# A change to a kernel

A Trainium2 kernel in Tile. Each change is traced through the code before it is run; then its result is given, and at the end why.

## The inputs

From the reference program:

~~~python
D_MODEL = 2048
BATCH = 1
SEQ = 512
DEPTH = 1
DEC_BATCH = 1
DEC_SEQ = 256
PAST_LEN = 128
SSM_WIDTH = 1024
SSM_GROUP = 16
SSM_GROUPS = SSM_WIDTH // SSM_GROUP
SSM_STATE = 64
ATT_HEADS = 4
ATT_HEAD_DIM = 128
ATT_V_DIM = 2 * ATT_HEAD_DIM
ATT_QK_WIDTH = ATT_HEADS * 2 * ATT_HEAD_DIM
ATT_WIDTH = ATT_HEADS * ATT_V_DIM
Q_BLOCK = 128
NUM_BUCKETS = 32
MAX_DISTANCE = 128
PLE_DIM = 256
IN_WIDTH = 2 * SSM_WIDTH + 2 * ATT_QK_WIDTH + 2 * ATT_WIDTH + 2 * D_MODEL
EPS = 1e-6
kernel_name = "hybrid_s5_diffattn_encoder"
_first_inputs = setup_inputs
_narrow_inputs = setup_inputs
~~~

The reference program's inputs, by name, type and shape:

~~~text
x_prompt: float32 [1, 512, 2048]
x_sample: float32 [1, 256, 2048]
p_prompt: float32 [1, 1, 512, 256]
p_sample: float32 [1, 1, 256, 256]
rel_bias: float32 [32, 4]
norm_g: float32 [1, 2048]
w_in: float32 [1, 2048, 10240]
ssm_lambda_re: float32 [1, 2, 64, 64]
ssm_lambda_im: float32 [1, 2, 64, 64]
ssm_log_dt: float32 [1, 2, 64]
ssm_b_re: float32 [1, 2, 64, 64, 16]
ssm_b_im: float32 [1, 2, 64, 64, 16]
ssm_c_re: float32 [1, 2, 64, 16, 64]
ssm_c_im: float32 [1, 2, 64, 16, 64]
ssm_d: float32 [1, 1024]
glu_w: float32 [1, 1024, 1024]
glu_b: float32 [1, 1024]
lam_q1: float32 [1, 128]
lam_k1: float32 [1, 128]
lam_q2: float32 [1, 128]
lam_k2: float32 [1, 128]
subln_g: float32 [1, 256]
w_branch_s: float32 [1, 1024, 2048]
w_branch_a: float32 [1, 1024, 2048]
w_out: float32 [1, 2048, 2048]
ple_norm_g: float32 [1, 2048]
ple_gate_w: float32 [1, 2048, 2048]
ple_proj_w: float32 [1, 256, 2048]
final_g: float32 [2048]
~~~

## The kernel

This version passes the check below. Parts that the changes do not touch are left out, as marked.

~~~python
from collections import deque
from contextlib import ExitStack
import numpy as np
import concourse.bass as bass
from concourse import mybir
F32 = mybir.dt.float32
F32R = mybir.dt.float32r
I32 = mybir.dt.int32
AF = mybir.ActivationFunctionType
ALU = mybir.AluOpType
T = 768
NT = 6
HT = 384
D = 2048
EPS = 1e-6
G = 64
LA = 4
SEQS = ((0, 64), (64, 32))
class Lane:
    def __init__(self):
        self.q = deque()
    def add(self, gen):
        self.q.append(gen)
    def adv(self, part):
        while self.q:
            try:
                next(self.q[0])
                return
            except StopIteration:
                self.q.popleft()
                if part == "P":
                    return
def build(tc, d, dbg=None):
    nc = tc.nc
    es = ExitStack()
    with es:
        es.enter_context(tc.manual_schedule())
        _build(tc, nc, d, es, dbg)
def _build(tc, nc, d, es, dbg):
    SB = dict(reuse_waits="tile")
    cp = es.enter_context(tc.tile_pool(name="const", bufs=1, side="right"))
    wp = es.enter_context(tc.tile_pool(name="wst", bufs=3, side="right"))
    ar = es.enter_context(tc.tile_pool(name="arena", bufs=1, side="right"))
    stp = es.enter_context(tc.tile_pool(name="stage", bufs=3, side="right"))
    sm = es.enter_context(tc.tile_pool(name="small", bufs=4, side="right"))
    ps = es.enter_context(tc.tile_pool(name="ps", bufs=1, space=bass.MemoryType.PSUM))
    dr = es.enter_context(tc.tile_pool(name="dr", bufs=1, space=bass.MemoryType.DRAM))
    def act(out, in_, func=AF.Copy, **kw):
        return nc.scalar.activation(out=out, in_=in_, func=func, **kw)
    def tt(out, a, b, op):
        return nc.vector.tensor_tensor(out=out, in0=a, in1=b, op=op)
    def ts(out, a, s1, s2=None, op0=ALU.mult, op1=None):
        if op1 is None:
            return nc.vector.tensor_scalar(out=out, in0=a, scalar1=s1, scalar2=None, op0=op0)
        return nc.vector.tensor_scalar(out=out, in0=a, scalar1=s1, scalar2=s2, op0=op0, op1=op1)
    def stt(out, a, s, b, op0, op1):
        return nc.vector.scalar_tensor_tensor(out=out, in0=a, scalar=s, in1=b, op0=op0, op1=op1)
    def mm(out, lhsT, rhs, start, stop, **kw):
        return nc.tensor.matmul(out, lhsT, rhs, start=start, stop=stop, **kw)
    def bank(i, name):
        return ps.tile([128, 512], F32, tag=f"b{i}", name=name)
    def dma(out, in_):
        return nc.sync.dma_start(out=out, in_=in_)
    M, A_, S_ = ALU.mult, ALU.add, ALU.subtract
    def split(h, l, x):
        act(h, x)
        tt(l, x, h.bitcast(F32), S_)
    lanes = []
    slot = [0]
    pend = []
    def later(fn, n=1):
        pend.append((slot[0] + n, fn))
    def slot_e():
        slot[0] += 1
        due = [f for s, f in pend if s <= slot[0]]
        pend[:] = [(s, f) for s, f in pend if s > slot[0]]
        for f in due:
            f()
        for ln in lanes:
            ln.adv("E")
    def slot_p():
        for ln in lanes:
            ln.adv("P")
    def flush():
        for _, f in pend:
            f()
        pend.clear()
    def cload(name, shape, eng=None):
        t = cp.tile(list(shape), F32, name="c_" + name)
        nc.scalar.dma_start(out=t, in_=d[name])
        return t
# ... lines 92 to 99 left out
    mhalf = cp.tile([128, NT], F32, name="mhalf")
    nc.vector.memset(mhalf, -0.5)
    def rsqrt_mean(out, ss, n):
        m = sm.tile(list(ss.shape), F32, tag="rsm", name="rsm")
        ts(m, ss, 1.0 / n, EPS, M, A_)
        nc.gpsimd.tensor_tensor(out=out, in0=m, in1=mhalf[:, :ss.shape[1]], op=ALU.pow)
    def dram(name, shape):
        return dr.tile(list(shape), F32, name="d_" + name)
    dsx = dram("sx", (1024, T))
    dsz = dram("sz", (1024, T))
# ... lines 110 to 112 left out
    dyr = dram("yr", (1024, T))
    dy = dram("y", (1024, T))
    dysz = dram("ysz", (1024, T))
# ... lines 116 to 121 left out
    def next_banks(n):
        r = [(rot[0] + i) % rot[1] for i in range(n)]
        rot[0] = (rot[0] + n) % rot[1]
        return r
    pieces = []
    raws, halves = {}, {}
    def wload(j):
        if j < len(pieces):
            blk, pi = pieces[j]
            r = wp.tile([128, 1024], F32, tag="raw", name=f"raw{j}")
            dma(r, blk.pieces[pi])
            raws[j] = r
    def wsplit(j):
        if j < len(pieces):
            r = raws.pop(j)
            h = wp.tile([128, 1024], F32R, tag="wh", name=f"wh{j}")
            l = wp.tile([128, 1024], F32R, tag="wl", name=f"wl{j}")
            split(h, l, r)
            halves[j] = (h, l)
    HALVES = ((0, HT), (HT, T))
    def diag(items, *stages):
        for i in range(len(items) + len(stages) - 1):
            for k, f in enumerate(stages):
                if 0 <= i - k < len(items):
                    f(*items[i - k])
    class Feat:
        def __init__(self, wname, blk, K, xs, evac, rngs=HALVES, pre=None, post=None):
            n = K // 8
            self.pieces = [d[wname][blk * n + i] for i in range(n)]
            self.K, self.xs, self.evac, self.rngs = K, xs, evac, rngs
            self.pre, self.post, self.wait = pre, post, 0
        def begin(self):
            self.acc = [bank(b, "acc")[:, :r[1] - r[0]] for b, r in zip(next_banks(len(self.rngs)), self.rngs)]
        def mms(self, pi, sub, wh, wl):
            xh, xl = self.xs
            for kk in range(4 * sub, 4 * sub + 4):
                k = pi * 8 + kk
                w = slice(kk * 128, kk * 128 + 128)
                for i, (ww, xx) in enumerate(((wl, xh), (wh, xl), (wh, xh))):
                    for acc, (lo, hi) in zip(self.acc, self.rngs):
                        mm(acc, ww[:, w], xx[k][:, lo:hi], start=(k == 0 and i == 0),
                           stop=(k == self.K - 1 and i == 2))
        def end(self):
            self.evac([(slice(*r), a) for a, r in zip(self.acc, self.rngs)])
    class Proj:
        def __init__(self, wname, i, xs, evac):
            self.pieces = [d[wname][i]]
            self.i, self.xs, self.evac = i, xs, evac
            self.pre = self.post = None
            self.wait = 0
        def begin(self):
            pass
        def mms(self, pi, sub, wh, wl):
            xh, xl = self.xs
            for b in (2 * sub, 2 * sub + 1):
                acc = [bank(i, "acc") for i in next_banks(2)]
                for k in range(2):
                    w = slice((2 * b + k) * 128, (2 * b + k + 1) * 128)
                    for i, (ww, xx) in enumerate(((wl, xh), (wh, xl), (wh, xh))):
                        for a, (lo, hi) in zip(acc, HALVES):
                            mm(a[:, :HT], ww[:, w], xx[k][:, lo:hi], start=(k == 0 and i == 0),
                               stop=(k == 1 and i == 2))
                self.evac(4 * self.i + b, acc)
        def end(self):
            pass
    class Tok:
        def __init__(self, wname, first, xs, evac):
            self.pieces = [d[wname][first + i] for i in range(4)]
            self.xs, self.evac = xs, evac
            self.pre = self.post = None
            self.wait = 0
        def begin(self):
            bks = [bank(b, "acc") for b in next_banks(3)]
            self.acc = [bks[i // 2][:, i % 2 * 256:i % 2 * 256 + 256] for i in range(NT)]
        def mms(self, pi, sub, wh, wl):
            xh, xl = self.xs
            for kk in (2 * sub, 2 * sub + 1):
                k = pi * 4 + kk
                w = slice(kk * 256, kk * 256 + 256)
                for t in range(NT):
                    tk = slice(t * 128, (t + 1) * 128)
                    for i, (xx, ww) in enumerate(((xh, wl), (xl, wh), (xh, wh))):
                        mm(self.acc[t], xx[k][:, tk], ww[:, w], start=(k == 0 and i == 0 and t % 2 == 0),
                           stop=(k == 15 and i == 2), skip_group_check=True)
        def end(self):
            self.evac(list(enumerate(self.acc)))
    def slot_tile(tag, dt=F32R):
        return ar.tile([128, T], dt, tag=tag, name=tag)
    blocks = []
    stage = {}
    def stg():
        return stp.tile([128, T], F32, tag="s", name="stg")
    R = cp.tile([128, T], F32, name="R")
    ones = cp.tile([128, 128], F32, name="ones")
    nc.vector.memset(ones, 1.0)
    def token_scale(acc, rs, pes_tag):
        yield
# ... lines 219 to 222 left out
        rsqrt_mean(rs, sp[:, 0:2 * NT].rearrange("p (t x) -> p t x", x=2)[:, :, 0], D)
        rb = stg()
        for t in range(NT):
            ts(rb[:, t * 128:(t + 1) * 128], ones, rs[:, t:t + 1])
        yield
        rp = [bank(4, "rps"), bank(5, "rps")]
        for t in range(NT):
            nc.tensor.transpose(rp[t // 3][:, t % 3 * 128:t % 3 * 128 + 128], rb[:, t * 128:(t + 1) * 128], ident)
        yield
        act(R[:, :HT], rp[0][:, :HT])
        nc.vector.tensor_copy(out=R[:, HT:], in_=rp[1][:, :HT])
        yield
        yield
    hh = [slot_tile(f"a{k}") for k in range(16)]
    hl = [slot_tile(f"a{16 + k}") for k in range(16)]
    rs_x = cp.tile([128, NT], F32, name="rs_x")
    ax_es = ExitStack()
    ax = ax_es.enter_context(tc.tile_pool(name="ax", bufs=1, side="left", **SB))
    praw = [ax.tile([128, T], F32, name=f"praw{k}") for k in range(2)]
    ph = [ax.tile([128, T], F32R, name=f"ph{k}") for k in range(2)]
    pl = [ax.tile([128, T], F32R, name=f"pl{k}") for k in range(2)]
    xraw = {}
    def x_load(i):
        if i < 8:
            xraw[i] = ax.tile([128, 2, T], F32, tag="xr", name="xr", bufs=4)
            dma(xraw[i], d["xT"][:, 2 * i:2 * i + 2])
    def x_gen():
        sqs = []
        accs = [ax.tile([128, T], F32, name=f"sqa{i}") for i in range(2)]
        def add(k, sq):
            e = nc.vector if k % 2 else nc.gpsimd
            a = accs[k % 2]
            if k < 2:
                e.tensor_copy(out=a, in_=sq)
            else:
                e.tensor_tensor(out=a, in0=a, in1=sq, op=A_)
        for s in range(10):
            if s < 8:
                for i in range(2):
                    k = 2 * s + i
                    x = xraw[s][:, i]
                    act(hh[k], x, AF.Copy, scale=norm_g[:, k:k + 1])
                    stt(hl[k], x, norm_g[:, k:k + 1], hh[k].bitcast(F32), M, S_)
            if s > 0:
                for k, sq in sqs:
                    add(k, sq)
                sqs = []
            if 0 < s < 9:
                for i in range(2):
                    k = 2 * s - 2 + i
                    sq = ax.tile([128, T], F32, tag="sq", name="sq", bufs=3)
                    act(sq, xraw[s - 1][:, i], AF.Square)
                    sqs.append((k, sq))
                x_load(s + 3)
# ... lines 277 to 281 left out
    def ev_pp(b, acc):
        s = ax.tile([128, T], F32, tag="pps", name="pps", bufs=4)
        act(s[:, :HT], acc[0][:, :HT])
        nc.vector.tensor_copy(out=s[:, HT:], in_=acc[1][:, :HT])
        later(lambda: dma(dpp[b * 128:(b + 1) * 128, :], s))
    for i in range(4):
        blocks.append(Proj("ple_p", i, (ph, pl), ev_pp))
    end_p = len(blocks)
    def ev_sx(b):
        def f(it):
            st = stg()
            o = st.rearrange("p (s k) -> p k s", s=8)
            v = lambda a: a.rearrange("p (k s) -> p k s", s=8)
            diag(it, lambda r, acc: tt(o[:, r.start // 8:r.stop // 8], v(acc), v(R[:, r]), M))
            later(lambda: dma(dsx[b * 128:(b + 1) * 128, :], st))
        return f
    def ev_silu(dst, b):
        def f(it):
            st = stg()
            diag(it, lambda r, acc: tt(st[:, r], acc, R[:, r], M),
                 lambda r, acc: act(acc, st[:, r], AF.Sigmoid),
                 lambda r, acc: tt(st[:, r], st[:, r], acc, M))
            later(lambda: dma(dst[b * 128:(b + 1) * 128, :], st))
        return f
    def ev_gate(dst, b, raw=False):
        def f(it):
            st = stg()
            fs = [lambda r, acc: tt(st[:, r], acc, R[:, r], M)]
            if not raw:
                fs.append(lambda r, acc: act(st[:, r], st[:, r], AF.Sigmoid))
            diag(it, *fs)
            later(lambda: dma(dst[b * 128:(b + 1) * 128, :], st))
        return f
    SX, SZ, Q_, K_, AZ, GS, GA = 0, 8, 16, 24, 32, 40, 56
    RAW = 4
    hx = (hh, hl)
    for b in range(8):
        blocks.append(Feat("w_in", SX + b, 16, hx, ev_sx(b),
                           post=(lambda: later(lambda: done.add("sx"), 2)) if b == 7 else None))
    blocks[-8].wait = 2
    for b in range(8):
        blocks.append(Feat("w_in", SZ + b, 16, hx, ev_silu(dsz, b),
                           post=(lambda: later(lambda: done.add("sz"), 2)) if b == 7 else None))
    for b in range(8):
        blocks.append(Feat("w_in", AZ + b, 16, hx, ev_silu(daz, b)))
    for b in range(16):
        blocks.append(Feat("w_in", GS + b, 16, hx, ev_gate(dgs, b)))
    for b in range(16 - RAW):
        blocks.append(Feat("w_in", GA + b, 16, hx, ev_gate(dga, b)))
    end_b1 = len(blocks)
    s5c = {}
    def s5_params(sp):
        pes = ExitStack()
        pp = pes.enter_context(tc.tile_pool(name="prep", bufs=1, side="left", **SB))
        F = [128, G]
        def t_(name, shape=F, dt=F32):
            return pp.tile(list(shape), dt, name="p_" + name)
        lre, lim, ldt = t_("lre"), t_("lim"), t_("ldt")
        for t, n in ((ldt, "ldt"), (lre, "lre"), (lim, "lim")):
            dma(t, d[n])
        oh = t_("oh", (32, 1024))
        dma(oh, d["onehot"])
        rb = t_("rb", (32, 4, 128))
        dma(rb, d["relb"])
        yield
        yield
        def dve_exp(out, x):
            xc, n, r, p, m = (t_(k + out.tensor.name) for k in ("xc", "en", "er", "ep", "em"))
            ts(xc, x, -87.0, 88.0, ALU.max, ALU.min)
            ts(n, xc, 1.4426950408889634, 12582912.0, M, A_)
            ts(n, n, -12582912.0, None, A_)
            stt(r, n, -0.693359375, xc, M, A_)
            stt(r, n, 2.12194440e-4, r, M, A_)
            cs = [1.9875691500e-4, 1.3981999507e-3, 8.3334519073e-3, 4.1665795894e-2,
                  1.6666665459e-1, 5.0000001201e-1]
            ts(p, r, cs[0], cs[1], M, A_)
            for c in cs[2:]:
                tt(p, p, r, M)
                ts(p, p, c, None, A_)
            tt(p, p, r, M)
            tt(p, p, r, M)
            tt(p, p, r, A_)
            ts(p, p, 1.0, None, A_)
            ts(n, n, 12582912.0 + 127.0, None, A_)
            e = t_("ee" + out.tensor.name, F, I32)
            nc.vector.tensor_scalar(out=e, in0=n.bitcast(I32), scalar1=23, scalar2=None, op0=ALU.logical_shift_left)
            tt(out, p, e.bitcast(F32), M)
            ts(m, x, -87.0, None, ALU.is_ge)
            tt(out, out, m, M)
        dt, mag, th, tmp = t_("dt"), t_("mag"), t_("th"), t_("tmp")
# ... lines 372 to 379 left out
        n, r, rh, sn, hs = t_("n"), t_("r"), t_("rh"), t_("sn"), t_("hs")
        ts(n, th, 0.15915494309189535, 12582912.0, M, A_)
        ts(n, n, -12582912.0, None, A_)
        rest = 2 * np.pi
        src = th
        for i in range(4):
            if i < 3:
                e = np.floor(np.log2(rest)) - 7
                c = float(np.floor(rest / 2.0 ** e) * 2.0 ** e)
            else:
                c = float(np.float32(rest))
            rest -= c
            stt(r, n, -c, src, M, A_)
            src = r
        PI = 3.1415925
        ts(r, r, -PI, PI, ALU.max, ALU.min)
        ts(rh, r, 0.5)
        act(sn, r, AF.Sin)
        act(hs, rh, AF.Sin)
        pw = t_("pw", (128, 9, 2, G))
        nc.vector.memset(pw[:, 0, 0], 1.0)
        nc.vector.memset(pw[:, 0, 1], 0.0)
        yield
        yield
        cs = t_("cs")
        tt(cs, hs, hs, M)
        ts(cs, cs, -2.0, 1.0, M, A_)
        tt(pw[:, 1, 0], mag, cs, M)
        tt(pw[:, 1, 1], mag, sn, M)
        ar_, ai_ = pw[:, 1, 0], pw[:, 1, 1]
        den, d2, nr, kr, ki = t_("den"), t_("d2"), t_("nr"), sp.tile(F, F32, name="kr"), sp.tile(F, F32, name="ki")
        tt(den, lre, lre, M)
        tt(d2, lim, lim, M)
        tt(den, den, d2, A_)
        nc.vector.reciprocal(out=den, in_=den)
        ts(nr, ar_, -1.0, None, A_)
        u1, u2 = t_("u1"), t_("u2")
        tt(u1, nr, lre, M)
# ... lines 418 to 437 left out
        a8r = sp.tile([128, 2, G], F32, name="a8r")
        a8i = sp.tile([128, 2, G], F32, name="a8i")
        for x in range(2):
            nc.vector.tensor_copy(out=a8r[:, x], in_=pw[:, 8, 0])
        ts(a8i[:, 0], pw[:, 8, 1], -1.0)
        nc.vector.tensor_copy(out=a8i[:, 1], in_=pw[:, 8, 1])
        tw = sp.tile([128, 2, G, 8], F32, name="tw")
        tq = sp.tile([128, 2, G, 8], F32, name="tq")
        f, b = slice(0, 64), slice(64, 128)
        for x in range(2):
            v = pw[:, :, x, :].rearrange("p t g -> p g t")
# ... lines 449 to 455 left out
        for h in range(4):
            bb = [bank(4, "bb"), bank(5, "bb")] if h % 2 == 0 else [bank(6, "bb"), bank(7, "bb")]
            yield
            for i in range(2):
                mm(bb[i], rb[:, h], oh[:, i * 512:(i + 1) * 512], True, True)
            yield
            o = pp.tile([128, 1024], F32, tag="bo", name="bo", bufs=2)
            for i in range(2):
                act(o[:, i * 512:(i + 1) * 512], bb[i])
            later(lambda h=h, o=o: dma(dbias[h], o))
        yield
        yield
# ... lines 468 to 470 left out
    def s5_half(hf, sp):
        tw, tq, kr, ki = (s5c[k] for k in ("tw", "tq", "kr", "ki"))
        GB = 32 * hf
        St = sp.tile([128, 96, 2, 32], F32, tag="st", name="st")
        U = sp.tile([128, 32, 96], F32, tag="u", name="u")
        dsx_v = dsx.rearrange("(g c) (s k) -> s c g k", c=16, s=8)
        for s in range(8):
            dma(U[16 * s:16 * s + 16], dsx_v[s][:, GB:GB + 32, :])
        nc.vector.memset(St[:, 0], 0.0)
        nc.vector.memset(St[:, 64], 0.0)
        ies = ExitStack()
        ip = ies.enter_context(tc.tile_pool(name="s5in", bufs=1, side="left", **SB))
        bds = []
        for i in range(2):
            bd = ip.tile([128, 2, 4, 32], F32, name=f"bd{i}")
            nc.vector.memset(bd, 0.0)
            bds.append(bd)
        bcs = {}
        def load_bc(b):
            if b < 8:
                bcs[b] = ip.tile([128, 4, 4, 16], F32, tag="bc", name="bc", bufs=2)
                dma(bcs[b], d["bc"][:, GB + 4 * b:GB + 4 * b + 4])
# ... lines 493 to 499 left out
        def flat(a):
            return a.rearrange("p g s c -> p g (s c)")
        def tmp2():
            return (ip.tile([128, 4, 8, 16], F32, tag="t1", name="t1"),
                    ip.tile([128, 4, 8, 16], F32, tag="t2", name="t2"))
# ... lines 505 to 524 left out
        def bbar(b):
            g = slice(GB + 4 * b, GB + 4 * b + 4)
            KR = kr[:, g].unsqueeze(2).to_broadcast(R4)
            KI = ki[:, g].unsqueeze(2).to_broadcast(R4)
            bc = bcs[b]
            BR, BI = bc[:, :, 0], bc[:, :, 1]
            bb = ip.tile([128, 2, 4, 16], F32, tag="bb", name="bb", bufs=2)
            u1 = ip.tile(R4, F32, tag="u1", name="u1")
            u2 = ip.tile(R4, F32, tag="u2", name="u2")
# ... lines 534 to 536 left out
            u1 = ip.tile(R4, F32, tag="u1", name="u1")
            u2 = ip.tile(R4, F32, tag="u2", name="u2")
# ... lines 539 to 545 left out
        def put_states(vps, b):
            gs = slice(4 * b, 4 * b + 4)
            for c0, n in SEQS:
                for x in range(2):
                    v = vps[x][:, :HT].rearrange("p (g k) -> p k g", g=4)
                    act(St[0:64, c0 + 1:c0 + n, x, gs], v[0:64, c0:c0 + n - 1])
                    hi, lo = c0 + n - 1, c0
                    act(St[64:128, c0 + 1:c0 + n, x, gs], v[64:128, hi:lo:-1])
        NB = 8
# ... lines 555 to 557 left out
        for b in range(NB + 1):
            if b > 0:
                wt = ip.tile([128, 2, 4, 128], F32, tag="wt", name="wt")
# ... lines 561 to 563 left out
                cprod(b - 1, ctx["c"], tq, q, 1, True)
                later(lambda q=q, b=b: dma(dq[hf * 8 + b - 1], q.rearrange("p x g s -> p (x g s)")))
                load_bc(b + 1)
            yield
# ... lines 568 to 575 left out
            if b < NB:
                w = ip.tile([128, 2, 4, 128], F32, tag="w", name="w")
                bb = ctx.pop(("bb", b))
                cprod(b, (bb[:, 0], bb[:, 1]), tw, w, 0, False)
            yield
# ... lines 581 to 587 left out
            if b > 0:
                if (b - 1) % 2 == 0:
                    ctx["kf"] = ip.tile([128, 2, 8, 16], F32, tag="kf", name="kf")
# ... lines 591 to 596 left out
            yield
            zp = None
            if b > 0 and b % 2 == 0:
                zp = bank(7, "zp")
# ... lines 601 to 604 left out
            if zp is not None:
                g8 = 4 * hf + b // 2 - 1
                z = ip.tile([128, 15, 16], F32, tag="z", name="z", bufs=2)
# ... lines 608 to 612 left out
                stt(z[:, 7], mask16, ssm_d[:, g8:g8 + 1], z[:, 7], M, A_)
                later(lambda z=z, g8=g8: dma(dz[g8 * 128:(g8 + 1) * 128, :], z.rearrange("p l c -> p (l c)")))
            if b + 1 < NB:
                bbar(b + 1)
# ... lines 617 to 624 left out
            if b < NB:
                q = ctx["q"] = ip.tile([128, 2, 4, 128], F32, tag="q", name="q", bufs=2)
                bc = bcs.pop(b)
                ctx["c"] = (bc[:, :, 2], bc[:, :, 3])
                cprod(b, ctx["c"], tq, q, 0, False)
# ... lines 630 to 633 left out
        op = oes.enter_context(tc.tile_pool(name="s5out", bufs=2, side="left", **SB))
        dz_v = dz.rearrange("(g c) z -> c g z", c=16)
        tps, qs = {}, {}
        def load_q(b):
            if b < NB:
                qs[b] = op.tile([128, 2, 4, 128], F32, tag="q", name="q")
                dma(qs[b].rearrange("p x g s -> p (x g s)"), dq[hf * 8 + b])
        def load_t(i):
            if i < 4:
                tps[i] = op.tile([128, 8, 128], F32, tag="tp", name="tp")
                g = slice(GB + 8 * i, GB + 8 * i + 8)
                for s in range(8):
                    dma(tps[i][16 * s:16 * s + 16], dz_v[:, g, (7 - s) * 16:(7 - s) * 16 + 128])
        a8r = s5c["a8r"][:, :, GB:GB + 32]
        a8i = s5c["a8i"][:, :, GB:GB + 32]
        for m in range(1, 64):
            if m < 32:
# ... lines 651 to 653 left out
                t1 = op.tile(sh, F32, tag="s1", name="s1")
                t2 = op.tile(sh, F32, tag="s2", name="s2")
# ... lines 656 to 661 left out
            else:
                prev, cur = St[:, m - 1], St[:, m]
                sh = [128, 2, 32]
                t1 = op.tile(sh, F32, tag="s1", name="s1")
                t2 = op.tile(sh, F32, tag="s2", name="s2")
# ... lines 667 to 670 left out
            if m % 3 == 0:
# ... lines 672 to 678 left out
                yield
        dyr_v = dyr.rearrange("(g c) (t k) -> t c g k", c=16, t=8)
        prevy = None
        for b in range(NB + 1):
            if prevy is not None:
                pb, yps = prevy
                if pb % 2 == 0:
                    Y = op.tile([128, 8, 96], F32, tag="y", name="y")
                act(Y[:, pb % 2 * 4:pb % 2 * 4 + 4].rearrange("p g k -> p (g k)"), yps[:, :HT])
                if pb % 2 == 1:
                    def st(Y=Y, g0=GB + 4 * pb - 4):
                        for t in range(8):
                            dma(dyr_v[t][:, g0:g0 + 8, :], Y[16 * t:16 * t + 16])
                    later(st)
            if b < NB:
                sb = op.tile([128, 4, 2, 96], F32, tag="sb", name="sb")
                gs = slice(4 * b, 4 * b + 4)
                for c0, n in SEQS:
                    for x in range(2):
                        v = St[:, c0:c0 + n, x, gs].rearrange("p k g -> p g k")
                        act(sb[0:64, :, x, c0:c0 + n], v[0:64])
                        nc.vector.tensor_copy(out=sb[64:128, :, x, c0:c0 + n], in_=v[64:128, :, ::-1])
                if b % 2 == 0:
                    load_t(b // 2 + 1)
            yield
            if b < NB:
                yps = bank(6 + b % 2, "yps")
                tp, q = tps[b // 2], qs.pop(b)
                for g in range(4):
                    o = yps[:, g * 96:(g + 1) * 96]
                    mm(o, tp[:, b % 2 * 4 + g], U[:, 4 * b + g], True, False)
                    mm(o, q[:, 0, g], sb[:, g, 0], False, False)
                    mm(o, q[:, 1, g], sb[:, g, 1], False, True)
                prevy = (b, yps)
                load_q(b + 2)
            yield
        yield
        yield
        oes.close()
    done = set()
    def s5_all():
        ses = ExitStack()
        sp = ses.enter_context(tc.tile_pool(name="s5", bufs=1, side="left", **SB))
        yield from s5_params(sp)
        while "sx" not in done:
            yield
            yield
        yield from s5_half(0, sp)
        yield from s5_half(1, sp)
        ses.close()
        yield
        yield
        while "sz" not in done:
            yield
            yield
        ges = ExitStack()
        gp = ges.enter_context(tc.tile_pool(name="gelu", bufs=2, side="left", **SB))
        for b in range(8):
            r = slice(b * 128, (b + 1) * 128)
            y = gp.tile([128, T], F32, tag="y", name="y")
            z = gp.tile([128, T], F32, tag="z", name="z")
            dma(y, dyr[r, :])
            dma(z, dsz[r, :])
            yield
            yield
            p = gp.tile([128, T], F32, tag="p", name="p")
            act(p, y, AF.Square)
            ts(p, p, 0.044715, 1.0, M, A_)
            tt(p, p, y, M)
            yield
            yield
            act(p, p, AF.Sigmoid, scale=1.5957691216057308)
            yn = gp.tile([128, T], F32, tag="yn", name="yn")
            v = lambda a: a.rearrange("p (t k) -> p k t", t=8)
            tt(yn.rearrange("p (k t) -> p k t", t=8), v(y), v(p), M)
            tt(z, z, yn, M)
            def st(r=r, yn=yn, z=z):
                dma(dy[r, :], yn)
                dma(dysz[r, :], z)
            later(st)
            yield
            yield
        yield
        yield
        yield
        yield
        ges.close()
    att = {}
    att_es = ExitStack()
    def open_att():
        att["p"] = att_es.enter_context(tc.tile_pool(name="att", bufs=1, side="left", **SB))
    def atile(tag, shape=(128, T), dt=F32R, bufs=1):
        return att["p"].tile(list(shape), dt, tag=tag, name=tag, bufs=bufs)
    def ev_v(h):
        def f(it):
            vh, vl = att["v", h] = (atile("vh", (128, NT, 256), bufs=2), atile("vl", (128, NT, 256), bufs=2))
            diag(it, lambda t, acc: act(vh[:, t], acc, AF.Copy, scale=rs_x[:, t:t + 1]),
                 lambda t, acc: stt(vl[:, t], acc, rs_x[:, t:t + 1], vh[:, t].bitcast(F32), M, S_))
        return f
    def ev_qk(h, c, n, s):
        def f(it):
            xh, xl = att[n, h, c] = (atile(f"{n}h{c}"), atile(f"{n}l{c}"))
            st = stg()
            diag(it, lambda r, acc: (stt(st[:, r], acc, s, R[:, r], M, M) if n == "q"
                                     else tt(st[:, r], acc, R[:, r], M)),
                 lambda r, acc: act(xh[:, r], st[:, r]),
                 lambda r, acc: tt(xl[:, r], st[:, r], xh[:, r].bitcast(F32), S_))
        return f
    for h in range(4):
        blocks.append(Tok("w_v", 4 * h, hx, ev_v(h)))
        for c in range(2):
            blocks.append(Feat("w_in", K_ + 2 * h + c, 16, hx, ev_qk(h, c, "k", 1.0)))
        for c in range(2):
            blocks.append(Feat("w_in", Q_ + 2 * h + c, 16, hx, ev_qk(h, c, "q", 128.0 ** -0.5),
                               post=(lambda h=h: lane.add(attention(h))) if c == 1 else None))
    for b in range(16 - RAW, 16):
        blocks.append(Feat("w_in", GA + b, 16, hx, ev_gate(dga, b, raw=True)))
    end_b2 = len(blocks)
    lamv = cload("lamv", (128, 4))
    nlam = cp.tile([128, 1], F32, name="nlam")
    subg8 = cp.tile([128, 2], F32, name="subg8")
    def lam_gen():
        pr = sm.tile([128, 2], F32, tag="lam", name="lampr")
        tt(pr, lamv[:, 0:2], lamv[:, 2:4], M)
        ts(subg8, subg, 0.8)
        yield
        lp = bank(7, "lamps")
        mm(lp[:, 0:2], ones, pr, True, True)
        yield
        e = sm.tile([128, 2], F32, tag="lam", name="lame")
        act(e, lp[:, 0:2], AF.Exp)
        tt(nlam, e[:, 1:2], e[:, 0:1], S_)
        ts(nlam, nlam, -(0.8 - 0.6), None, A_)
        yield
        yield
    def attention(h):
# ... lines 815 to 821 left out
        S, P_, SU, W, O, N_ = {}, {}, {}, {}, {}, {}
        def geo(u):
            return (0, 4, 384 - 128 * u) if u < 4 else (512, 2, 384 - 128 * (u - 4))
        def scores(u):
            ko, nk, bo = geo(u)
            n = nk * 128
            S[u] = [bank(4, "s0"), bank(5, "s1")]
            qs = slice(u * 128, (u + 1) * 128)
            for c in range(2):
                (qh, ql), (kh, kl) = qq[c], kk[c]
                ks = slice(ko, ko + n)
                mm(S[u][c][:, :n], qh[:, qs], kl[:, ks], True, False)
                mm(S[u][c][:, :n], ql[:, qs], kh[:, ks], False, False)
                mm(S[u][c][:, :n], qh[:, qs], kh[:, ks], False, True)
        def soft1(u):
            ko, nk, bo = geo(u)
            n = nk * 128
            p = atile("p", (128, 2, 512), F32, bufs=2)
            mx = sm.tile([128, 2], F32, tag="mx", name="mx")
            su = sm.tile([128, 2], F32, tag="su", name="su")
            for c in range(2):
                nc.vector.tensor_tensor_reduce(
                    out=p[:, c, :n], in0=S[u][c][:, :n], in1=tb[:, bo:bo + n], scale=1.0, scalar=-3.0e38,
                    op0=ALU.add, op1=ALU.max, accum_out=mx[:, c:c + 1])
            ts(mx, mx, -1.0)
            for c in range(2):
                act(p[:, c, :n], p[:, c, :n], AF.Exp, bias=mx[:, c:c + 1], accum_out=su[:, c:c + 1])
            P_[u], SU[u] = p, su
        def soft2(u):
            n = geo(u)[1] * 128
            p, su = P_[u], SU[u]
            r = sm.tile([128, 2], F32, tag="r", name="r")
            s1 = sm.tile([128, 1], F32, tag="s1", name="s1")
            nc.vector.reciprocal(out=r, in_=su)
            stt(s1, r[:, 1:2], nlam, su[:, 0:1], M, M)
            stt(p[:, 0, :n], p[:, 1, :n], s1, p[:, 0, :n], M, A_)
            SU[u] = r
        def wt_pe(u):
            nk = geo(u)[1]
            W[u] = bank(6, "wt")
            for i in range(nk):
                nc.tensor.transpose(W[u][:, i * 128:(i + 1) * 128], P_[u][:, 0, i * 128:(i + 1) * 128], ident)
        def wt_split(u):
            n = geo(u)[1] * 128
            wh, wl = atile("wth", (128, 512)), atile("wtl", (128, 512))
            split(wh[:, :n], wl[:, :n], W[u][:, :n])
            W[u] = (wh, wl)
        def pv(u):
            ko, nk, _ = geo(u)
            O[u] = bank(7, "o")
            wh, wl = W[u]
            for i in range(nk):
                w = slice(i * 128, (i + 1) * 128)
                t = ko // 128 + i
                mm(O[u][:, :256], wh[:, w], vl[:, t], i == 0, False)
                mm(O[u][:, :256], wl[:, w], vh[:, t], False, False)
                mm(O[u][:, :256], wh[:, w], vh[:, t], False, i == nk - 1)
        def onorm(u):
            o, r = O[u][:, :256], SU[u]
            on = atile("on", (128, 256), F32, bufs=2)
            ss = sm.tile([128, 1], F32, tag="oss", name="oss")
            rs = sm.tile([128, 1], F32, tag="ors", name="ors")
            act(on, o, AF.Square, scale=r[:, 0:1], accum_out=ss)
            rsqrt_mean(rs, ss, 256)
            tt(rs, rs, r[:, 0:1], M)
            act(on, o, AF.Copy, scale=rs)
            N_[u] = on
        def ot_pe(u):
            O[u] = bank(7, "ot")
            for e in range(2):
                nc.tensor.transpose(O[u][:, e * 128:(e + 1) * 128], N_[u][:, e * 128:(e + 1) * 128], ident)
        def ot_out(u):
            ot = atile("ot", (128, 2, 128), F32, bufs=2)
            for e in range(2):
                act(ot[:, e], O[u][:, e * 128:(e + 1) * 128], AF.Copy, scale=subg8[:, e:e + 1])
            dst = do[h * 256:(h + 1) * 256, u * 128:(u + 1) * 128].rearrange("(e p) t -> p e t", p=128)
            later(lambda: dma(dst, ot))
        yield
        scores(0)
# ... lines 901 to 928 left out
    def y_prep():
        raw = {}
        def ld(ks):
            for k in ks:
                raw[k] = stg()
                dma(raw[k], dy[k * 128:(k + 1) * 128, :])
        def sp(ks):
            for k in ks:
                yh[k], yl[k] = slot_tile(f"a{k}"), slot_tile(f"a{16 + k}")
                split(yh[k], yl[k], raw.pop(k))
        yield
        yield
# ... lines 941 to 954 left out
    def ld_stage(key, src):
        def f():
            stage[key] = stg()
            dma(stage[key], src)
        return f
    def ev_glu(b):
        def f(it):
            st, z = stg(), stage.pop(("ysz", b))
            y2h[b], y2l[b] = slot_tile(f"a{8 + b}"), slot_tile(f"a{24 + b}")
            diag(it, lambda r, acc: act(st[:, r], acc, AF.Sigmoid, bias=glu_b[:, b:b + 1]),
                 lambda r, acc: tt(st[:, r], st[:, r], z[:, r], M),
                 lambda r, acc: act(y2h[b][:, r], st[:, r]),
                 lambda r, acc: tt(y2l[b][:, r], st[:, r], y2h[b][:, r].bitcast(F32), S_))
        return f
    for b in range(8):
        blocks.append(Feat("glu_w", b, 8, (yh, yl), ev_glu(b),
                           pre=ld_stage(("ysz", b), dysz[b * 128:(b + 1) * 128, :])))
    end_c = len(blocks)
    oh_, ol_, tsb, mh, ml, gas = {}, {}, {}, {}, {}, {}
    ypool = {}
    y_es, ef_es = ExitStack(), ExitStack()
    def ytile(i, dt=F32R):
        return ypool["p"].tile([128, T], dt, tag=f"y{i}", name=f"y{i}")
# ... lines 978 to 991 left out
    TS = [f"a{i}" for i in range(8)] + [f"a{i}" for i in range(16, 24)]
    def ev_ds(b):
        def f(it):
            tsb[b] = slot_tile(TS[b], F32)
            g = stage.pop(("gs", b))
            diag(it, lambda r, acc: tt(tsb[b][:, r], acc, g[:, r], M))
        return f
    def m_tile(b):
        if b < 8:
            return slot_tile(f"a{8 + b}"), slot_tile(f"a{24 + b}")
        if b < 12:
            return ytile(16 + b - 8), ytile(20 + b - 8)
        return slot_tile(TS[b - 12]), slot_tile(TS[b - 8])
    def ev_da(b):
        def f(it):
            mh[b], ml[b] = m_tile(b)
            g = stage.pop(("ga", b))
            if b >= 16 - RAW:
                act(g, g, AF.Sigmoid)
            diag(it, lambda r, acc: tt(g[:, r], acc, g[:, r], M),
                 lambda r, acc: tt(g[:, r], g[:, r], tsb[b][:, r], A_),
                 lambda r, acc: act(mh[b][:, r], g[:, r]),
                 lambda r, acc: tt(ml[b][:, r], g[:, r], mh[b][:, r].bitcast(F32), S_))
        return f
# ... lines 1016 to 1024 left out
    rs_h = cp.tile([128, NT], F32, name="rs_h")
    rs_o = cp.tile([128, NT], F32, name="rs_o")
    def sum_squares(name, b, r, sq):
        if b == 0:
            nc.vector.tensor_copy(out=ef[name][:, r], in_=sq[:, r])
        else:
            tt(ef[name][:, r], ef[name][:, r], sq[:, r], A_)
    def hn_split(k):
        if k < 4:
            nh[k], nl[k] = slot_tile(TS[8 + k]), slot_tile(TS[12 + k])
        else:
            nh[k], nl[k] = m_tile(k - 4)
        act(nh[k], ht[k], AF.Copy, scale=ple_g[:, k:k + 1])
        stt(nl[k], ht[k], ple_g[:, k:k + 1], nh[k].bitcast(F32), M, S_)
    def ev_e(b):
        def f(it):
            h = ht[b] = ytile(b, F32)
            x = stage.pop(("x", b))
            diag(it, lambda r, acc: tt(h[:, r], acc, x[:, r], A_),
                 lambda r, acc: act(x[:, r], h[:, r], AF.Square),
                 lambda r, acc: sum_squares("sqh", b, r, x))
            if b < 4:
                later(lambda: hn_split(b), 2)
        return f
    for b in range(16):
        blocks.append(Feat("w_out", b, 16, (mh, ml), ev_e(b), pre=ld_stage(("x", b), d["xT"][:, b])))
    end_e = len(blocks)
    def hn_gen():
        for ks in ((4, 5, 6, 7), (8, 9, 10, 11), (12, 13), (14, 15)):
            for k in ks:
                hn_split(k)
            if ks[0] == 14:
                lane.add(token_scale(ef["sqh"], rs_h, "h"))
            yield
            yield
    PRO, SAM = ((0, 512),), ((512, T),)
    def ev_f(b, last=False):
        def f(it):
            h, p, st = ht[b], stage.pop(("pp", b)), stg()
            diag(it, lambda r, acc: tt(st[:, r], acc, R[:, r], M),
                 lambda r, acc: act(st[:, r], st[:, r], AF.Sigmoid),
                 lambda r, acc: tt(st[:, r], st[:, r], p[:, r], M),
                 lambda r, acc: tt(h[:, r], h[:, r], st[:, r], A_),
                 lambda r, acc: act(p[:, r], h[:, r], AF.Square),
                 lambda r, acc: sum_squares("sqo", b, r, p),
                 lambda r, acc: act(h[:, r], h[:, r], AF.Copy, scale=final_g[:, b:b + 1]))
        return f
    def f_block(b, rngs, post=None):
        lo, hi = rngs[0][0], rngs[-1][1]
        def pre():
            t = stage["pp", b] = stg()
            dma(t[:, lo:hi], dpp[b * 128:(b + 1) * 128, lo:hi])
        return Feat("ple_g_w", b, 16, (nh, nl), ev_f(b), rngs=rngs, pre=pre, post=post)
    def out_prompt():
        yield
        sp = bank(6, "ssps")
        for t in range(4):
            mm(sp[:, 2 * t:2 * t + 2], ef["sqo"][:, t * 128:(t + 1) * 128], ones[:, 0:2], True, True)
        yield
        rsqrt_mean(rs_o[:, 0:4], sp[:, 0:8].rearrange("p (t x) -> p t x", x=2)[:, :, 0], D)
        rb = slot_tile(TS[9 - 8], F32)[:, :512]
        for t in range(4):
            ts(rb[:, t * 128:(t + 1) * 128], ones, rs_o[:, t:t + 1])
        yield
        rp = bank(4, "rps")
        for t in range(4):
            nc.tensor.transpose(rp[:, t * 128:t * 128 + 128], rb[:, t * 128:(t + 1) * 128], ident)
        yield
        act(rb, rp)
        for b in range(16):
            h = ht[b][:, 0:512]
            (nc.gpsimd if b % 3 == 2 else nc.vector).tensor_tensor(out=h, in0=h, in1=rb, op=M)
            later(lambda b=b, h=h: dma(d["ypT"][b * 128:(b + 1) * 128, :], h))
            if b % 2 == 1:
                yield
                yield
    for b in range(12):
        blocks.append(f_block(b, HALVES))
    for b in range(12, 16):
        blocks.append(f_block(b, PRO, post=(lambda: lane.add(out_prompt())) if b == 15 else None))
    for b in range(12, 16):
        blocks.append(f_block(b, SAM))
    def out_sample():
        tps = {}
        def tr(t, i, bs, bk=None):
            if (t, i) not in tps:
                tps[t, i] = bank(bk, "otp")
            for b in bs:
                nc.tensor.transpose(tps[t, i][:, b % 4 * 128:b % 4 * 128 + 128],
                                    ht[b][:, 512 + t * 128:640 + t * 128], ident)
        free = [4, 5, 6, 7] + next_banks(4)
        order = [(0, 0), (0, 1), (0, 2), (1, 0), (1, 1), (1, 2), (0, 3), (1, 3)]
        for (t, i), bk in zip(order[:6], free):
            tr(t, i, range(4 * i, 4 * i + 4), bk)
        tr(0, 3, range(12, 15), free[6])
        sp = bank(free[7], "ssps")
        for t in range(2):
            o = 512 + t * 128
            mm(sp[:, 2 * t:2 * t + 2], ef["sqo"][:, o:o + 128], ones[:, 0:2], True, True)
        rsqrt_mean(rs_o[:, 4:6], sp[:, 0:4].rearrange("p (t x) -> p t x", x=2)[:, :, 0], D)
        tr(0, 3, (15,))
        for n, (t, i) in enumerate(order):
            if n == 1:
                tr(1, 3, range(12, 16), free[0])
            o = slot_tile(TS[n], F32)[:, :512]
            if n % 2:
                ts(o, tps[t, i], rs_o[:, 4 + t:5 + t])
            else:
                act(o, tps[t, i], AF.Copy, scale=rs_o[:, 4 + t:5 + t])
            (nc.scalar if n % 2 else nc.sync).dma_start(
                out=d["ys"][t * 128:(t + 1) * 128, i * 512:(i + 1) * 512], in_=o)
    def run_blocks(lo, hi):
        for j in range(start_of[lo], start_of[hi]):
            blk, pi = pieces[j]
            if pi == 0:
                if blk.pre:
                    blk.pre()
                blk.begin()
            for f in hooks.pop(j, ()):
                f()
            wload(j + LA)
            wsplit(j + 2)
            wh, wl = halves.pop(j)
            for sub in range(2):
                slot_e()
                blk.mms(pi, sub, wh, wl)
                slot_p()
            if pi == len(blk.pieces) - 1:
                if blk.wait:
                    later(blk.end, blk.wait)
                else:
                    blk.end()
                if blk.post:
                    blk.post()
    hooks = {}
    start_of = []
# ... lines 1161 to 1164 left out
    def drain():
        while lane.q or lane2.q:
            slot_e()
            slot_p()
# ... lines 1169 to 1182 left out
    wsplit(1)
    lane.add(x_gen())
    lane.add(s5_all())
    run_blocks(0, end_b1)
    drain()
    open_att()
    lane.add(lam_gen())
    hooks[start_of[end_b2] - 2] = [lambda: lane2.add(y_prep())]
    run_blocks(end_b1, end_b2)
    drain()
    att_es.close()
    flush()
    ypool["p"] = y_es.enter_context(tc.tile_pool(name="y", bufs=1, side="left", **SB))
    lane.add(o_prep())
    run_blocks(end_b2, end_d)
    drain()
    efp = ef_es.enter_context(tc.tile_pool(name="ef", bufs=1, side="left", **SB))
    ef["sqh"] = efp.tile([128, T], F32, name="sqh")
    hooks[start_of[end_e] - 1] = [lambda: lane2.add(hn_gen())]
    run_blocks(end_d, end_e)
    ef["sqo"] = slot_tile(TS[0], F32)
# ... lines 1204 to 1207 left out
    out_sample()
    for n, t in (("sx", dsx), ("sz", dsz), ("az", daz), ("gs", dgs), ("ga", dga), ("y", dy), ("ysz", dysz),
                 ("bias", dbias), ("o", do)):
        if dbg and n in dbg:
# ... lines 1212 to 1214 left out
def _bucket(rel):
    n = abs(rel)
    b = n if n < 8 else 8 + sum(n >= c for c in (12, 16, 23, 32, 46, 64, 91))
    return b + (16 if rel > 0 else 0)
def layout(i):
    c = np.ascontiguousarray
    i = {k: np.asarray(v) for k, v in i.items()}
    def feat(w):
        K, N = w.shape
        return c(w.reshape(K // 1024, 8, 128, N // 128, 128).transpose(3, 0, 2, 1, 4).reshape(-1, 128, 1024))
    def tok(w, n):
        K, N = w.shape
        kp = 1024 // n
        return c(w.reshape(K // (128 * kp), kp, 128, N // n, n).transpose(3, 0, 2, 1, 4).reshape(-1, 128, 1024))
    def col(v):
        return c(v.reshape(-1, 128).T)
# ... lines 1231 to 1237 left out
    return {
        "xT": c(np.concatenate([i["x_prompt"][0], i["x_sample"][0]], 0).T.reshape(16, 128, T).transpose(1, 0, 2)),
        "ident": np.eye(128, dtype=np.float32),
        "mask16": np.tile(np.eye(16, dtype=np.float32), (8, 1)),
        "onehot": onehot,
        "relb": c(np.repeat(i["rel_bias"][:, :, None], 128, 2)),
        "norm_g": col(i["norm_g"][0]),
        "w_in": feat(np.concatenate([w_in[:, :4096], w_in[:, 5120:]], 1)),
        "w_v": tok(w_in[:, 4096:5120], 256),
        "lre": dirn(i["ssm_lambda_re"]),
        "lim": dirn(i["ssm_lambda_im"]),
        "ldt": c(np.repeat(i["ssm_log_dt"][0][:, None, :], 64, 1).reshape(128, 64)),
        "bc": c(bc.reshape(128, 64, 4, 16)),
        "ssm_d": col(i["ssm_d"][0]),
# ... lines 1252 to 1264 left out
OUTS = {"ypT": (D, 512), "ys": (256, D)}
def outputs(r):
    return np.ascontiguousarray(r["ypT"].T).reshape(1, 512, D), r["ys"].reshape(1, 256, D)
def kernel(**inputs):
# ... lines 1269 to 1273 left out
    d = {k[3:]: nc.dram_tensor(k, a.shape, mybir.dt.from_np(a.dtype), kind="ExternalInput").ap()
         for k, a in arrays.items()}
    for n, shape in OUTS.items():
        d[n] = nc.dram_tensor("out_" + n, shape, F32, kind="ExternalOutput").ap()
# ... lines 1278 to 1282 left out
~~~

## The check

Each version is built for the chip and then run in the instruction-level simulator with its race detector on. The run must end, and the outputs must be finite and agree with the reference within bounds. A version can fail by a data race, a semaphore race, a deadlock, NaN or inf, wrong values, a read of memory that it has not written, or a refusal by the build. The simulator fills memory that was never written with NaN and refuses most reads of bytes that still belong to an earlier tile. Tile gives a tile its slot at its first write; tiles of one tag take their slots in the order in which the code first writes them, while other ready work may be reordered; a deadlock over slots is found when the kernel is built.

## Change 1, to the kernel above

~~~diff
--- before.py
+++ after.py
@@ -317,7 +317,7 @@
     hx = (hh, hl)
     for b in range(8):
         blocks.append(Feat("w_in", SX + b, 16, hx, ev_sx(b),
-                           post=(lambda: later(lambda: done.add("sx"), 2)) if b == 7 else None))
+                           post=(lambda b=b: later(lambda: done.add(f"sx{b // 4}"), 2)) if b % 4 == 3 else None))
     blocks[-8].wait = 2
     for b in range(8):
         blocks.append(Feat("w_in", SZ + b, 16, hx, ev_silu(dsz, b),
@@ -720,10 +720,13 @@
         ses = ExitStack()
         sp = ses.enter_context(tc.tile_pool(name="s5", bufs=1, side="left", **SB))
         yield from s5_params(sp)
-        while "sx" not in done:
+        while "sx0" not in done:
             yield
             yield
         yield from s5_half(0, sp)
+        while "sx1" not in done:
+            yield
+            yield
         yield from s5_half(1, sp)
         ses.close()
         yield
@@ -733,29 +736,36 @@
             yield
         ges = ExitStack()
         gp = ges.enter_context(tc.tile_pool(name="gelu", bufs=2, side="left", **SB))
-        for b in range(8):
-            r = slice(b * 128, (b + 1) * 128)
-            y = gp.tile([128, T], F32, tag="y", name="y")
-            z = gp.tile([128, T], F32, tag="z", name="z")
-            dma(y, dyr[r, :])
-            dma(z, dsz[r, :])
-            yield
-            yield
-            p = gp.tile([128, T], F32, tag="p", name="p")
-            act(p, y, AF.Square)
-            ts(p, p, 0.044715, 1.0, M, A_)
-            tt(p, p, y, M)
-            yield
-            yield
-            act(p, p, AF.Sigmoid, scale=1.5957691216057308)
-            yn = gp.tile([128, T], F32, tag="yn", name="yn")
-            v = lambda a: a.rearrange("p (t k) -> p k t", t=8)
-            tt(yn.rearrange("p (k t) -> p k t", t=8), v(y), v(p), M)
-            tt(z, z, yn, M)
-            def st(r=r, yn=yn, z=z):
-                dma(dy[r, :], yn)
-                dma(dysz[r, :], z)
-            later(st)
+        yz, ps_ = {}, {}
+        def g_load(b):
+            if b < 8:
+                yz[b] = gp.tile([128, T], F32, tag="y", name="y"), gp.tile([128, T], F32, tag="z", name="z")
+                dma(yz[b][0], dyr[b * 128:(b + 1) * 128, :])
+                dma(yz[b][1], dsz[b * 128:(b + 1) * 128, :])
+        g_load(0)
+        yield
+        yield
+        for b in range(9):
+            if b < 8:
+                y = yz[b][0]
+                p = ps_[b] = gp.tile([128, T], F32, tag="p", name="p")
+                act(p, y, AF.Square)
+                ts(p, p, 0.044715, 1.0, M, A_)
+                tt(p, p, y, M)
+                act(p, p, AF.Sigmoid, scale=1.5957691216057308)
+            if b > 0:
+                r = slice(b * 128 - 128, b * 128)
+                y, z = yz.pop(b - 1)
+                p = ps_.pop(b - 1)
+                yn = gp.tile([128, T], F32, tag="yn", name="yn")
+                v = lambda a: a.rearrange("p (t k) -> p k t", t=8)
+                tt(yn.rearrange("p (k t) -> p k t", t=8), v(y), v(p), M)
+                tt(z, z, yn, M)
+                def st(r=r, yn=yn, z=z):
+                    dma(dy[r, :], yn)
+                    dma(dysz[r, :], z)
+                later(st)
+            g_load(b + 1)
             yield
             yield
         yield
~~~

### Trace

1. The hunks, in order.
   - Hunk 1: the `post` of SX blocks 3 and 7 now adds `sx0` or `sx1` to `done`. Before, only block 7 added `sx`.
   - Hunk 2: `s5_all` waits for `sx0` before `s5_half(0, sp)` and for `sx1` before `s5_half(1, sp)`. It touches the DRAM tile `dsx` and moves S5 work on banks 4 to 7 earlier, beside SX blocks 4 to 7.
   - Hunk 3: the gelu loop becomes a pipeline of 9 trips with one `yield` pair each. `g_load(b + 1)` prefetches. Pool `gelu` keeps `bufs=2` and tags `y`, `z`, `p`, `yn`, each [128, 768] F32. The names `yz` and `ps_` are new.

2. Hunk 1, the closure. Is the right name added? `lambda b=b:` binds b at definition, and `blk.post()` is called without arguments. b=3 gives `3 // 4` = 0, so `sx0`; b=7 gives `sx1`; every other b has `None`. `blocks[-8].wait = 2` still picks SX block 0.

3. Hunk 2, the rows. `dsx_v = dsx.rearrange("(g c) (s k) -> s c g k", c=16, s=8)` is sliced `GB:GB + 32`. For `hf=0` that is groups 0 to 31, rows 0 to 511, which SX blocks 0 to 3 write at `dsx[b * 128:(b + 1) * 128, :]`. For `hf=1` it is rows 512 to 1023, blocks 4 to 7. The flags match the rows.

4. Is every store traced before its load? Block 3 ends in slot s: `blk.end()` pends its store for s+1, and `post` pends the `done.add` for s+2. In slot s+2 `slot_e` runs due functions before it advances the lanes, so the store precedes any U load. Block 0 is evacuated two slots late, yet blocks 1 to 3 take 4 slots each (2 pieces times 2 subs), so its store is also out by then. `dsx` is a pool tile, so Tile derives the load's wait from the store traced earlier.

5. Can the second `while` spin for ever? `s5_half` ends on an even pair of yields, and the loop yields in pairs, so the E/P phase holds. `sx1` is added within `run_blocks(0, end_b1)` because blocks continue whatever the lane does, and `drain()` calls `slot_e`, which runs `pend`. It terminates.

6. Does the earlier S5 work collide over banks or space? It uses banks 4 to 7; `s5_params` already used banks 4 to 7 in the same phase, from the same lane. The set-up of `rot` and the close of `ax` are in left-out lines and are not guessed at. The left pools are opened by one generator in the same nesting as before. Nothing printed goes wrong here.

7. Hunk 3, names and operands. `yz[b]` is filled by `g_load(b)` before trip b reads `yz[b][0]`, and popped in trip b+1. `ps_[b]` is written by `act(p, y, AF.Square)` before `ts` and `tt`. Every operand is an F32 SBUF tile of the former kind. Trip 8 does only block 7's tail, and `g_load(9)` does nothing. The size is 4 tags times 2 slots times 3072 B, 24576 B as before.

8. Slots of `y`, by hand. `y0` is loaded before the loop, `y1` at the end of trip 0, `y2` at the end of trip 1. The last reader of `y0` is `tt(yn..., v(y), v(p), M)` in trip 1, emitted above `g_load(2)`. So `y2` waits on work already ahead of it, and the tag is sound.

9. Slots of `p` and `yn`. `p0` is last read in trip 1; `p2` is written in trip 2. `yn0` is written in trip 1 and its store leaves through `later`, due at the next `slot_e`; `yn2` is first written in trip 3. Both tags have their last access out before reuse.

10. Slots of `z`: does its store also leave in time? Trip 1 runs in the E part of some slot s. It emits `tt(z, z, yn, M)` on `z0`, then `later(st)`, which puts `dma(dysz[r, :], z)` into `pend` for s+1. Then, with no yield between, it calls `g_load(2)`: a third `z` tile, and at once `dma(yz[b][1], dsz[...])`, its first write. With `bufs=2`, `z0` and `z1` hold both slots; `z1` is still needed in trip 2. So `z2` must take `z0`'s slot, while `z0`'s last reader has not yet been emitted.

11. What order do the two DMAs have? Both go through `dma`, which is `nc.sync.dma_start`. The build is under `tc.manual_schedule()`, so the load of `z2` stands on the sync stream before the store of `z0`, which appears one slot later. The load may write only after `z0` is released, and that release needs all `z0` accessors, the store included. The store stands behind the load on that same in-order stream. The load waits for the store and the store cannot be issued: a cycle.

12. Could another line have covered this? In the former loop the `yield` pair after `later(st)` let `slot_e` emit the store before the next `gp.tile` for `z`, and the reuse came a full block later. In the new loop the `yield` pair stands below `g_load(b + 1)`, so the store comes after the reuse. `flush()` is called only after the attention phase. A third slot would have avoided it, but the pool says `bufs=2`. The cycle holds on every schedule, starting at trip 1 and again at trips 2 to 6.

13. Alternatives for the symptom. If the slot were handed over without a wait, the late store of `z0` would meet bytes of `z2`, a stale read or wrong values. Tile gives a slot at the first write and holds it until every accessor is done, so the expected form is a slot deadlock found at the build.

14. Weighing. The `dsx` split, the closures, and tags `y`, `p` and `yn` hold. The one fault is certain: the load of `z2` precedes, on the sync stream, the store that must free its slot. The forecast is a deadlock when the kernel is built, with a stale access as the lesser possibility.

Verdict before the run: it deadlocks (chance of passing: 6 in 100).

### Result

The version deadlocked.

~~~text
DeadlockException: Deadlock detected!
Tile z_8858 (needed by I-8860, InstDMACopy from kernel.py::63) is waiting for a slot of tag 'z' (without tag= or offset=, a tile's tag is its name) of pool 'gelu' (bufs=2); all of that tag's slots are held by z_8783, z_8816.
If the tiles on a line above must be live at the same time, raise bufs= for their tag or give some of them another tag.
  line 1288, in kernel: with tile.TileContext(nc) as tc:
~~~

## Trying a fix

Steps 10 and 11 found it: `z_8858`, written by load `I-8860`, is the third `z` tile, and `z_8783` and `z_8816` hold both slots of `bufs=2`. One repair is a slot covering the deferred store; a third for `z` alone keeps the prefetch distance.

~~~diff
--- before.py
+++ after.py
@@ -740,5 +740,5 @@
         def g_load(b):
             if b < 8:
-                yz[b] = gp.tile([128, T], F32, tag="y", name="y"), gp.tile([128, T], F32, tag="z", name="z")
+                yz[b] = gp.tile([128, T], F32, tag="y", name="y"), gp.tile([128, T], F32, tag="z", name="z", bufs=3)
                 dma(yz[b][0], dyr[b * 128:(b + 1) * 128, :])
                 dma(yz[b][1], dsz[b * 128:(b + 1) * 128, :])
~~~

The load of the fourth `z` tile, in trip 2, is the first to reuse a slot, and the first tile's store is emitted before that trip. Later reuses follow the same order. The pool grows by 3072 B to 27648 B per partition, opened after the larger `s5` pool closes. The remaining risk is a fault the deadlock hid, perhaps from the earlier S5 start beside left-out bank lines. Chance of passing: 90 in 100.

The patched version passed the check.

The run confirms that a third `z` slot ends the deadlock; the patched version was not run on a chip. The patch cures the fault for the check, adds no order and keeps the whole change, at 3072 B more per partition. Moving `g_load(b + 1)` below the `yield` pair would keep two slots but give up the lead of the loads. The `dsx` split passed only together with the new loop, so no run proves it alone.

## Why change 1 failed

The deciding rule has two halves: a tile takes its slot at its first write, which the check states, and a slot is freed only after all accessors of the old tile, which is how Tile releases tiles. An accessor still queued in `pend` counts as soon as it is traced, even when that is behind the load that needs the slot. In the previous version no load of a `z` tile stood between `later(st)` and the `yield` pair, so `slot_e` emitted the store before the next `z` tile was written, and its slot was reused a block later still.

On a chip. The build stops while the instructions are being ordered, so no program exists and nothing reaches a chip.

The trace in hindsight. Steps 10 and 11 decided it, and the patched version bears them out. Recounted, with two slots reuse occurs in trips 1 to 6, and the 24576 bytes are right for the failing version.

Step 6 is false in "The left pools are opened by one generator": `_build` opens `ax` on the left itself, and `att`, `y` and `ef` are opened outside that generator too. Only `s5`, `prep`, `s5in`, `s5out` and `gelu` belong to it. The forecast did not depend on this.

In step 5 the closing pair of yields of `s5_half` is printed, but "so the E/P phase holds" rests partly on its left-out lines. Step 12's "only" for `flush()` holds for printed lines alone, and its "on every schedule" is shown only for the order of the code, which this build keeps under `tc.manual_schedule()`.

The failing run settles step 13: a slot deadlock, not a stale access. The trace named no second fault, and the patched version showed none.

To carry over. When a loop is changed to prefetch a tile while a store or other use of an old tile of that tag is still deferred, count the live tiles per tag at the prefetch and check that the deferred use is issued before the load that needs its slot.
